# A change to a kernel

A Trainium2 kernel in raw Bass. Each change is traced through the code before it is run; then its result is given, and at the end why.

## The inputs

From the reference program:

~~~python
D_MODEL = 1024
BATCH = 1
SEQ = 256
DEPTH = 1
HEAD_DIM = 64
NSA_HEADS = 8
NSA_KV_GROUPS = 2
NSA_HPG = NSA_HEADS // NSA_KV_GROUPS
NSA_WIDTH = NSA_HEADS * HEAD_DIM
NSA_KV_COLS = NSA_KV_GROUPS * HEAD_DIM
FOX_HEADS = 8
FOX_WIDTH = FOX_HEADS * HEAD_DIM
CMP_BLOCK = 32
CMP_STRIDE = 16
CMP_HIDDEN = 256
SEL_BLOCK = 64
SEL_TOPN = 16
SEL_Q_BLOCK = 32
WINDOW = 512
Q_BLOCK = 128
N_EXPERTS = 32
TOP_K = 4
D_FF = D_MODEL
SWIGLU_LIMIT = 7.0
SWIGLU_ALPHA = 1.702
RMS_EPS = 1e-6
NEG_INF = -1e30
FORCED_SCORE = 1e9
S1 = NSA_WIDTH
S2 = S1 + 6 * NSA_KV_COLS
S3 = S2 + 3 * NSA_HEADS
S4 = S3 + 3 * FOX_WIDTH
S5 = S4 + FOX_HEADS
D_IN = S5 + 2 * D_MODEL
kernel_name = 'hybrid_nsa_fox_moe_block'
~~~

The reference program's inputs, by name, type and shape:

~~~text
x: float32 [1, 256, 1024]
g_attn: float32 [1, 1024]
w_in: float32 [1, 1024, 4896]
qn_nsa: float32 [1, 64]
kn_cmp: float32 [1, 64]
kn_sel: float32 [1, 64]
kn_win: float32 [1, 64]
pos_cmp_k: float32 [1, 32, 64]
w_ck1: float32 [1, 2048, 256]
b_ck1: float32 [1, 256]
w_ck2: float32 [1, 256, 64]
b_ck2: float32 [1, 64]
pos_cmp_v: float32 [1, 32, 64]
w_cv1: float32 [1, 2048, 256]
b_cv1: float32 [1, 256]
w_cv2: float32 [1, 256, 64]
b_cv2: float32 [1, 64]
b_nsa_gate: float32 [1, 24]
qn_fox: float32 [1, 64]
kn_fox: float32 [1, 64]
b_forget: float32 [1, 8]
w_up_nsa: float32 [1, 512, 1024]
w_up_fox: float32 [1, 512, 1024]
b_merge: float32 [1, 2048]
w_out: float32 [1, 1024, 1024]
g_mlp: float32 [1, 1024]
w_router: float32 [1, 1024, 32]
b_router: float32 [1, 32]
w_e_gate: float32 [1, 32, 1024, 1024]
b_e_gate: float32 [1, 32, 1024]
w_e_up: float32 [1, 32, 1024, 1024]
b_e_up: float32 [1, 32, 1024]
w_e_down: float32 [1, 32, 1024, 1024]
b_e_down: float32 [1, 32, 1024]
~~~

## The kernel

This version passes the check below. Parts that the changes do not touch are left out, as marked.

~~~python
from contextlib import ExitStack
import concourse.bass as bass
from concourse import mybir
ALU = mybir.AluOpType
ACT = mybir.ActivationFunctionType
F32 = mybir.dt.float32
I32 = mybir.dt.int32
AX = mybir.AxisListType
P = 128
T = 256
NT = T // P
D = 1024
KD = D // P
DH = 64
DE = DH + 1
HN = 8
G = 2
HF = 8
NC = 16
CMP_BLOCK, CMP_STRIDE = 32, 16
E = 32
C = 64
ROUNDS = T // C
TOPK = 4
EPS = 1e-6
NEG = -1e30
SCALE = DH ** -0.5
LIMIT, SWISH = 7.0, 1.702
SLOTS = 6
SLOPES = [2.0 ** (-8.0 * (h + 1) / HN) for h in range(HN)]
C_Q, C_KV = 0, 512
C_KW, C_GATE = 1024, 1280
C_FQ, C_FK, C_FV, C_FL, C_MERGE = 1304, 1816, 2328, 2840, 2848
R_GA, R_GM, R_PK, R_PV, R_BK1, R_BV1, R_BM = 0, 8, 16, 32, 48, 50, 52
R_QN, R_KC, R_KS, R_KW, R_QF, R_KF, R_ALL = 68, 69, 70, 71, 72, 73, 74
B_GATE, B_CK2, B_CV2, B_ROUTER, B_ALL = 0, 32, 96, 160, 192
def build(nc, a, out):
    with ExitStack() as ctx:
        def sb(name, shape, dt=F32):
            return ctx.enter_context(nc.sbuf_tensor(name, shape, dt))
        def sem(name):
            return ctx.enter_context(nc.semaphore(name))
        banks = [ctx.enter_context(nc.psum_tensor(f"bank{i}", [P, 512], F32)) for i in range(4)]
        bank45 = ctx.enter_context(nc.psum_tensor("bank45", [P, 2, 512], F32))
        bank67 = ctx.enter_context(nc.psum_tensor("bank67", [P, 2, 512], F32))
        PJ = [banks[0], banks[1]]
        S = [banks[2], banks[3]]
        TB = [bank45[:, 0, :], bank45[:, 1, :]]
        OB = [bank67[:, 0, :], bank67[:, 1, :]]
# ... lines 50 to 54 left out
        heads = sb("heads", [P, 7168])
        late = sb("late", [P, 4096])
        work = sb("work", [P, 2304])
        vrow = sb("vrow", [R_ALL, P])
        vcol = sb("vcol", [P, R_ALL])
        scaled = sb("scaled", [P, 18])
# ... lines 61 to 63 left out
        ident = sb("ident", [P, P])
        causal = sb("causal", [P, T])
        before = sb("before", [P, P])
# ... lines 67 to 71 left out
        cneg = sb("cneg", [P, NT, NC])
        slot_no = sb("slot_no", [P, C])
        t_pos = sb("t_pos", [P, NT])
        bias_e = sb("bias_e", [P, E, 2, KD])
        small = sb("small", [P, 640])
        route = sb("route", [P, (ROUNDS * E + 2) * 4])
        total_i = sb("total_i", [1, 2], I32)
        def tok(off, n):
            return rows[:, off:off + NT * n * DE].rearrange("p (t h d) -> p t h d", t=NT, h=n)
# ... lines 81 to 95 left out
        e_rows = late[0:E, 0:2048].rearrange("p (m n) -> p m n", m=2)
        v_block = late[:, 2560:3072].rearrange("p (h d) -> p h d", h=HN)
        mergeT = late[:, :].rearrange("p (c t) -> p c t", t=T)
        def feat(off, n):
            return heads[0:DE, off:off + n * T].rearrange("p (h t) -> p h t", t=T)
        qT, ksT, kwT = feat(0, HN), feat(2048, G), feat(2560, G)
        fqT, fkT = feat(3072, HF), feat(5120, HF)
        yT = heads[:, 0:2048].rearrange("p (k t) -> p k t", t=T)
        def hb(off, n=512):
            return heads[:, off:off + n]
        e_x, e_g, e_sig, e_u, e_h, e_yT = (hb(2048 + 512 * i).rearrange("p (k s) -> p k s", s=C) for i in range(6))
        e_y = heads[0:C, 5120:6144]
        b_down = heads[0:E, 6144:7168]
        sq = [work[:, 512 * i:512 * i + 512] for i in range(2)]
        blk = [work[:, 1024 + 512 * i:1536 + 512 * i].rearrange("p (m g i) -> p m g i", m=16, g=G) for i in range(2)]
# ... lines 111 to 113 left out
        cur = [0]
        def sm_(n, shape=None, **kw):
            v = small[:, cur[0]:cur[0] + n]
            cur[0] += n
            assert cur[0] <= 640
            return v.rearrange(shape, **kw) if shape else v
# ... lines 120 to 122 left out
        gate = sm_(48, "p (t n) -> p t n", t=NT)
# ... lines 124 to 131 left out
        now = sm_(8)
# ... lines 133 to 145 left out
        chosen = work[:, 384:448].rearrange("p (t e) -> p t e", t=NT)
        comb = work[:, 448:512].rearrange("p (t e) -> p t e", t=NT)
        hot = work[:, 512:640].rearrange("p (t s) -> p t s", t=NT)
        hotw = work[:, 640:768].rearrange("p (t s) -> p t s", t=NT)
        hotT = work[0:C, 768:1024].rearrange("p (t q) -> p t q", t=NT)
        combT = work[0:E, 1024:1280].rearrange("p (t q) -> p t q", t=NT)
        ebias = work[:, 1280:1296]
        rv0 = route[:, 0:4]
        x_in, vec_in, small_in, ebias_in, bdown_in, out_sent = map(sem, (
            "x_in", "vec_in", "small_in", "ebias_in", "bdown_in", "out_sent"))
# ... lines 156 to 159 left out
        vec_turned, vec_kept = sem("vec_turned"), sem("vec_kept")
# ... lines 161 to 174 left out
        o_turned, oT_made, up_done, y_made, out_done, x1_made = map(sem, (
            "o_turned", "oT_made", "up_done", "y_made", "out_done", "x1_made"))
        lg_done, sel_made, pos_done, route_made, comb_turned, combT_made, bd_done, bd_added = map(sem, (
            "lg_done", "sel_made", "pos_done", "route_made", "comb_turned", "combT_made", "bd_done", "bd_added"))
        hot_made, gathered, ex_made = sem("hot_made"), sem("gathered"), sem("ex_made")
        hotw_made, hotw_turned, hotT_made = sem("hotw_made"), sem("hotw_turned"), sem("hotT_made")
        half_done = {m: sem(f"expert_{m}_half_done") for m in ("gate", "up", "down")}
        mat_done = {m: sem(f"expert_{m}_done") for m in ("gate", "up", "down")}
        gate_read, g_made, sig_made, up_read, eh_made = map(sem, (
            "gate_read", "g_made", "sig_made", "up_read", "eh_made"))
        yT_kept, y_turned, y_kept, spread_done, added, rows_added = map(sem, (
            "yT_kept", "y_turned", "y_kept", "spread_done", "added", "rows_added"))
        def gain_of(r):
            return vcol[:, r:r + 1]
        UNITS = [(q_tok, qT, 2 * i, scaled[:, 16:17]) for i in range(4)] \
            + [(ks_tok, ksT, 0, gain_of(R_KS)), (kw_tok, kwT, 0, gain_of(R_KW))] \
            + [(fk_tok, fkT, 2 * i, gain_of(R_KF)) for i in range(4)] \
            + [(fq_tok, fqT, 2 * i, scaled[:, 17:18]) for i in range(4)]
        CHAIN = 4
        block = ctx.enter_context(nc.Block())
        w_in = a["w_in"][0].rearrange("(k p) n -> p k n", p=P)
        def in_cols(c0, n):
            return [(w_in[:, :, c0:c0 + n], 0, n)]
        BLOCKS = [
# ... lines 199 to 212 left out
        FIRST = (SLOTS - len(BLOCKS) % SLOTS) % SLOTS
# ... lines 214 to 225 left out
        def wait_block(eng, name):
            s, v = arrives[name]
            eng.wait_ge(ring_in[s], v)
        ex_half = {"gate": (0, 1), "up": (2, 3), "down": (4, 5)}
        ex_src = {"gate": "w_e_gate", "up": "w_e_up", "down": "w_e_down"}
        def col(ap, n):
            return ap.unsqueeze(2).to_broadcast([ap.shape[0], ap.shape[1], n])
        @block.sync
        def _(sp):
            sp.dma_start(x[:, :, :], a["x"][0].rearrange("(t p) n -> p t n", p=P)).then_inc(x_in, 16)
            for i, (name, pieces, k, n) in enumerate(BLOCKS):
                if i >= SLOTS:
                    sp.wait_ge(*freed[BLOCKS[i - SLOTS][0]])
                for src, c0, w in pieces:
                    sp.dma_start(view[name][:, :, c0:c0 + w], src).then_inc(ring_in[slot_of[name]], 16)
            def expert_loads(e, free):
                for m in ("gate", "up", "down"):
                    src = a[ex_src[m]][0, bass.ds(e, 1)] if not isinstance(e, int) else a[ex_src[m]][0, e:e + 1]
                    src = src.rearrange("o (k p) n -> p (o k) n", p=P)
                    for h in range(2):
                        s = ex_half[m][h]
                        sp.wait_ge(x_in, 16)
                        sp.wait_ge(*free(m, h))
                        sp.dma_start(ring[:, s, :].rearrange("p (k n) -> p k n", k=4),
                                     src[:, 4 * h:4 * h + 4, :]).then_inc(ring_in[s], 16)
            last = [b[0] for b in BLOCKS[-SLOTS:]]
            expert_loads(0, lambda m, h: freed[last[ex_half[m][h]]])
            with sp.Fori(1, E) as it:
                expert_loads(it, lambda m, h: ((half_done if h == 0 else mat_done)[m], it))
            sp.wait_ge(route_made, 1)
            total = sp.value_load(total_i[0:1, 0:1], min_val=E, max_val=ROUNDS * E)
            with sp.If(total > E):
                with sp.Fori(E, total) as it:
                    expert_loads(it & (E - 1), lambda m, h: ((half_done if h == 0 else mat_done)[m], it))
            sp.wait_ge(rows_added, total)
            sp.dma_start(out[0].rearrange("(t p) n -> p t n", p=P), x[:, :, :]).then_inc(out_sent, 16)
            sp.wait_ge(out_sent, 16)
        @block.gpsimd
        def _(pool):
            n = [0]
            def step(ins):
                n[0] += 1
                ins.then_inc(pool_step, 1)
                pool.wait_ge(pool_step, n[0])
            nc.gpsimd.memset(vrow[:, :], 1.0).then_inc(vrow_set, 1)
            step(nc.gpsimd.memset(minus_half, -0.5))
            step(nc.gpsimd.memset(ident[:, :], 0.0))
            nc.gpsimd.affine_select(out=ident[:, :], in_=ident[:, :], compare_op=ALU.not_equal, fill=1.0,
                                    base=0, pattern=[[-1, P]], channel_multiplier=1).then_inc(consts_made, 1)
            step(nc.gpsimd.memset(ones[:, :], 1.0))
            nc.gpsimd.affine_select(out=upto[:, :], in_=ones[:, :], compare_op=ALU.is_ge, fill=0.0,
                                    base=0, pattern=[[1, P]], channel_multiplier=-1)
            nc.gpsimd.affine_select(out=before[:, :], in_=ones[:, :], compare_op=ALU.is_gt, fill=0.0,
                                    base=0, pattern=[[1, P]], channel_multiplier=-1)
            step(nc.gpsimd.memset(causal[:, :], 0.0))
            nc.gpsimd.affine_select(out=causal[:, :], in_=causal[:, :], compare_op=ALU.is_ge, fill=NEG,
                                    base=P, pattern=[[-1, T]], channel_multiplier=1)
            nc.gpsimd.iota(t_pos[:, :], pattern=[[P, NT]], base=0, channel_multiplier=1,
                           allow_small_or_imprecise_dtypes=True)
            nc.gpsimd.iota(slot_no[:, :], pattern=[[1, C]], base=0, channel_multiplier=0,
                           allow_small_or_imprecise_dtypes=True)
            step(nc.gpsimd.memset(cmask[:, :, :], 1.0))
            step(nc.gpsimd.affine_select(out=cmask[:, :, :], in_=cmask[:, :, :], compare_op=ALU.is_ge, fill=0.0,
                                         base=1 - CMP_BLOCK, pattern=[[P, NT], [-CMP_STRIDE, NC]], channel_multiplier=1))
            nc.gpsimd.tensor_scalar(cneg[:, :, :], cmask[:, :, :], -1.0, -NEG, ALU.add, ALU.mult)
            step(nc.gpsimd.memset(spread[:, :], 0.0))
            nc.gpsimd.affine_select(out=spread[:, :].rearrange("p (h c) -> p h c", h=HN),
                                    in_=spread[:, :].rearrange("p (h c) -> p h c", h=HN),
                                    compare_op=ALU.not_equal, fill=1.0, base=0,
                                    pattern=[[0, HN], [-1, NC]], channel_multiplier=1)
            step(nc.gpsimd.memset(own_head[:, :], 1.0))
            step(nc.gpsimd.affine_select(out=own_head[:, :], in_=own_head[:, :], compare_op=ALU.is_ge, fill=0.0,
                                         base=0, pattern=[[-NC, HN]], channel_multiplier=1))
            nc.gpsimd.affine_select(out=own_head[:, :], in_=own_head[:, :], compare_op=ALU.is_ge, fill=0.0,
                                    base=NC - 1, pattern=[[NC, HN]], channel_multiplier=-1)
            nc.gpsimd.memset(blk[0], 0.0)
            nc.gpsimd.memset(blk[1], 0.0)
            for h in range(HN):
                nc.gpsimd.memset(q_tok[:, :, h, DH:DE], SLOPES[h] / SCALE)
            nc.gpsimd.memset(fq_tok[:, :, :, DH:DE], 1.0 / SCALE)
            for g in range(G):
                nc.gpsimd.iota(ck65[:, g, DH:DE], pattern=[[0, 1]], base=CMP_BLOCK - 1, channel_multiplier=CMP_STRIDE,
                               allow_small_or_imprecise_dtypes=True)
            for g in range(G):
                nc.gpsimd.iota(ks_tok[:, :, g, DH:DE], pattern=[[P, NT], [0, 1]], base=0, channel_multiplier=1,
                               allow_small_or_imprecise_dtypes=True)
                last = nc.gpsimd.iota(kw_tok[:, :, g, DH:DE], pattern=[[P, NT], [0, 1]], base=0, channel_multiplier=1,
                                      allow_small_or_imprecise_dtypes=True)
            last.then_inc(consts_made, 1)
            for i, r in enumerate([rr] + [rrq[:, 0:G]] * 4 + [rrq] * 4 + [ck_r[0:NC, :]] + [rrq] * 2 + [rr]):
                pool.wait_ge(mean_made, i + 1)
                nc.gpsimd.tensor_tensor(r, r, minus_half[0:r.shape[0], 0:r.shape[1]], ALU.pow).then_inc(inv_made, 1)
        @block.scalar
        def _(act):
            n = [0]
            def step(ins):
                n[0] += 1
                ins.then_inc(a_step, 1)
                act.wait_ge(a_step, n[0])
# ... lines 325 to 330 left out
            for r0, name in ((R_QN, "qn_nsa"), (R_KC, "kn_cmp"), (R_KS, "kn_sel"), (R_KW, "kn_win"),
                             (R_QF, "qn_fox"), (R_KF, "kn_fox")):
                act.dma_start(vrow[r0:r0 + 1, 0:DH], a[name]).then_inc(vec_in, 16)
            act.dma_start(e_rows[:, 0, :], a["b_e_gate"][0]).then_inc(ebias_in, 16)
            act.dma_start(e_rows[:, 1, :], a["b_e_up"][0]).then_inc(ebias_in, 16)
            for c0, w, name in ((B_GATE, 24, "b_nsa_gate"), (B_GATE + 24, 8, "b_forget"), (B_CK2, DH, "b_ck2"),
                                (B_CV2, DH, "b_cv2"), (B_ROUTER, E, "b_router")):
                act.dma_start(brow[:, c0:c0 + w], a[name]).then_inc(small_in, 16)
# ... lines 339 to 341 left out
            def two(ap):
                return ap.unsqueeze(2).to_broadcast([P, G, 2, DH])
            for i in range(12):
# ... lines 345 to 357 left out
                elif b == 1:
                    nc.scalar.activation(vw[:, t], ps[:, 128:256].rearrange("p (g d) -> p g d", g=G), ACT.Copy)
                    nc.scalar.activation(gates[:, t], ps[:, 256:288], ACT.Copy).then_inc(gates_kept, 1)
                    nc.scalar.activation(sq[i % 2][:, 0:P], ps[:, 0:128], ACT.Square).then_inc(proj_read_a, 1)
                    if t == 1:
                        act.wait_ge(gates_kept, 2)
                        nc.scalar.activation(gate[:, :, :], gates[:, :, 0:24], ACT.Tanh, scale=0.5).then_inc(gates_tanh, 1)
                        nc.scalar.activation(fa[:, :, :], gates[:, :, 24:32], ACT.Abs).then_inc(f_abs, 1)
                        act.wait_ge(f_abs, 1)
# ... lines 367 to 369 left out
                elif b == 5:
                    nc.scalar.activation(fv[:, t], ps[:, :].rearrange("p (h d) -> p h d", h=HF), ACT.Copy).then_inc(proj_read_a, 1)
                else:
                    nc.scalar.activation(sq[i % 2], ps[:, :], ACT.Square).then_inc(proj_read_a, 1)
# ... lines 374 to 384 left out
            for m in range(24):
# ... lines 386 to 392 left out
                if m < 16:
                    act.wait_ge(merge_done, m + 1)
                    nc.scalar.activation(mergeT[:, m, :], PJ[m % 2][:, 0:T], ACT.Tanh, scale=0.5,
                                         bias=scaled[:, m:m + 1]).then_inc(merge_made, 1)
            act.wait_ge(o_done, 3)
            act.dma_start(b_down, a["b_e_down"][0]).then_inc(bdown_in, 16)
            act.wait_ge(sel_made, 1)
            nc.scalar.activation(lg[:, :, :], lg[:, :, :], ACT.Exp).then_inc(sel_made, 1)
            def y_out(at):
                act.wait_ge(mat_done["down"], at)
                nc.scalar.activation(e_yT, banks[3][:, :].rearrange("p (k s) -> p k s", s=C), ACT.Copy).then_inc(yT_kept, 1)
                act.wait_ge(y_turned, at)
                nc.scalar.activation(e_y, bank45[0:C, :, :].rearrange("p b n -> p (b n)"), ACT.Copy).then_inc(y_kept, 1)
            def expert(it, first):
                if not first:
                    y_out(it)
                act.wait_ge(g_made, it + 1)
                nc.scalar.activation(e_sig, e_g, ACT.Sigmoid, scale=SWISH).then_inc(sig_made, 1)
                act.wait_ge(hotw_turned, it + 1)
                nc.scalar.activation(hotT, bank67[0:C, 0, 0:T].rearrange("p (t q) -> p t q", t=NT), ACT.Copy).then_inc(hotT_made, 1)
            act.wait_ge(route_made, 1)
            total = act.value_load(total_i[0:1, 0:1], min_val=E, max_val=ROUNDS * E)
            expert(0, True)
            with act.Fori(1, total) as it:
                expert(it, False)
            y_out(total)
        @block.vector
        def _(dve):
            n = [0]
            def step(ins):
                n[0] += 1
                ins.then_inc(v_step, 1)
                dve.wait_ge(v_step, n[0])
            n_inv = [0]
            def inv_rms(dst, src, width):
                nc.vector.tensor_scalar(dst, src, 1.0 / width, EPS, ALU.mult, ALU.add).then_inc(mean_made, 1)
                n_inv[0] += 1
                dve.wait_ge(inv_made, n_inv[0])
            def norm_rows(made):
                for t in range(NT):
                    step(nc.vector.tensor_tensor_reduce(xn[:, t, :], x[:, t, :], x[:, t, :], 1.0, 0.0,
                                                        ALU.mult, ALU.add, ss[:, t:t + 1]))
                inv_rms(rr, ss, D)
                for t in range(NT):
                    nc.vector.tensor_scalar(xn[:, t, :], x[:, t, :], rr[:, t:t + 1], None, ALU.mult).then_inc(made, 1)
            def keep_hT(gain_col, bank_list, turned_sem, base):
                for j in range(4):
                    dve.wait_ge(turned_sem, base + 1)
                    nc.vector.tensor_tensor(hT[:, 2 * j:2 * j + 2, :], bank_list[j][:, :].rearrange("p (k t) -> p k t", k=2),
                                            col(vcol[:, gain_col + 2 * j:gain_col + 2 * j + 2], T), ALU.mult).then_inc(hT_made, 1)
            dve.wait_ge(x_in, 16)
            norm_rows(xn_made)
            dve.wait_ge(vec_turned, 1)
            step(nc.vector.tensor_copy(vcol[:, :], TB[0][:, 0:R_ALL]))
            nc.vector.tensor_scalar(scaled[:, 0:16], vcol[:, R_BM:R_BM + 16], 0.5, None, ALU.mult)
            nc.vector.tensor_scalar(scaled[:, 16:17], vcol[:, R_QN:R_QN + 1], SCALE, None, ALU.mult)
            nc.vector.tensor_scalar(scaled[:, 17:18], vcol[:, R_QF:R_QF + 1], SCALE, None, ALU.mult)
            dve.wait_ge(vec_turned, 2)
            nc.vector.tensor_copy(bias_e[:, :, :, :].rearrange("p e m k -> p m k e"),
                                  TB[1].rearrange("p (m k e) -> p m k e", m=2, k=KD)).then_inc(vec_kept, 1)
            keep_hT(R_GA, [PJ[0], PJ[1], S[0], S[1]], xn_turned, 0)
            def head_norm(i, c0, n_heads, dst):
                ps = PJ[i % 2]
                dve.wait_ge(proj_read_a, i + 1)
                step(nc.vector.tensor_reduce(ssq[:, 0:n_heads], sq[i % 2][:, 0:n_heads * DH].rearrange("p (h d) -> p h d", d=DH),
                                             AX.X, ALU.add))
                inv_rms(rrq[:, 0:n_heads], ssq[:, 0:n_heads], DH)
                nc.vector.tensor_tensor(dst, ps[:, c0:c0 + n_heads * DH].rearrange("p (h d) -> p h d", d=DH),
                                        col(rrq[:, 0:n_heads], DH), ALU.mult).then_inc(proj_read_v, 1)
            for t in range(NT):
                head_norm(t, 256, G, ks_tok[:, t, :, 0:DH])
# ... lines 464 to 526 left out
            def keep_unit(u):
                src, dst, h0, gain = UNITS[u]
                dve.wait_ge(turned, u + 1)
                nc.vector.tensor_scalar(dst[:, h0:h0 + 2, :], TB[1][0:DE, :].rearrange("p (h t) -> p h t", h=2),
                                        gain[0:DE, :], None, ALU.mult).then_inc(kept_v, 1)
# ... lines 532 to 559 left out
            def row_max(m):
                dve.wait_ge(s_done, m + 1)
                if m >= 2:
                    dve.wait_ge(p_made, m - 1)
                b = m % 2
                nc.vector.tensor_tensor_reduce(sm[b][:, 0:P], S[b][:, 0:P], causal[:, P:T], 1.0, NEG * 2,
                                               ALU.add, ALU.max, mx[:, b, 0:1])
                step(nc.vector.tensor_tensor_reduce(sm[b][:, P:384], S[b][:, P:384], causal[:, :], 1.0, NEG * 2,
                                                    ALU.add, ALU.max, mx[:, b, 1:2]))
                nc.vector.tensor_scalar(nmx[:, b, :], mx[:, b, :], -1.0, None, ALU.mult).then_inc(s_max, 1)
            def keep_pT(m):
                dve.wait_ge(p_turned, m + 1)
                nc.vector.tensor_copy(prT[m % 2], TB[m % 2][:, 0:384]).then_inc(pT_made, 1)
# ... lines 573 to 637 left out
            step(nc.vector.reciprocal(tot[:, 6:8], tot[:, 4:6]))
            nc.vector.tensor_tensor(comb[:, :, :], comb[:, :, :], col(tot[:, 6:8], E), ALU.mult).then_inc(sel_made, 1)
            dve.wait_ge(sel_made, 3)
            dve.wait_ge(pos_done, 1)
# ... lines 642 to 661 left out
            dve.wait_ge(comb_turned, 1)
            nc.vector.tensor_copy(combT, OB[0][0:E, 0:T].rearrange("p (t q) -> p t q", t=NT)).then_inc(combT_made, 1)
            dve.wait_ge(bd_done, 1)
            for t in range(NT):
                for h in range(2):
                    last = nc.vector.tensor_tensor(x[:, t, 512 * h:512 * h + 512], x[:, t, 512 * h:512 * h + 512],
                                                   banks[2 * t + h][:, :], ALU.add)
            last.then_inc(bd_added, 1)
            def expert(it, first):
                k = [0]
                def chain(ins):
                    k[0] += 1
                    ins.then_inc(v_loop_step, 1)
                    dve.wait_ge(v_loop_step, it * CHAIN + k[0])
                e = it if isinstance(it, int) else it & (E - 1)
                rv = route[:, :].rearrange("p (s j) -> p s j", j=4)
                rcols = rv[:, it:it + 2, :] if isinstance(it, int) else rv[:, bass.ds(it, 2), :]
                chain(nc.vector.tensor_copy(now.rearrange("p (s j) -> p s j", j=4), rcols))
                bcols = bias_e[:, e:e + 1, :, :] if isinstance(e, int) else bias_e[:, bass.ds(e, 1), :, :]
                chain(nc.vector.tensor_copy(ebias, bcols.rearrange("p e m k -> p (e m k)")))
                if not first:
                    dve.wait_ge(hotw_turned, it)
                for t in range(NT):
                    last = nc.vector.tensor_scalar(hotw[:, t, :], slot_no[:, :], now[:, t:t + 1], now[:, 2 + t:3 + t], ALU.is_equal, ALU.mult)
                last.then_inc(hotw_made, 1)
                dve.wait_ge(gathered, it + 1)
                for t in range(NT):
                    last = nc.vector.tensor_scalar(hot[:, t, :], slot_no[:, :], now[:, 4 + t:5 + t], None, ALU.is_equal)
                last.then_inc(hot_made, 1)
                dve.wait_ge(mat_done["gate"], it + 1)
                nc.vector.tensor_tensor(e_g, banks[1][:, :].rearrange("p (k s) -> p k s", s=C), col(ebias[:, 0:KD], C), ALU.add).then_inc(gate_read, 1)
                dve.wait_ge(gate_read, it + 1)
                nc.vector.tensor_scalar(e_g, e_g, LIMIT, None, ALU.min).then_inc(g_made, 1)
                if not first:
                    add_rows(it - 1)
                dve.wait_ge(mat_done["up"], it + 1)
                nc.vector.tensor_tensor(e_u, banks[2][:, :].rearrange("p (k s) -> p k s", s=C), col(ebias[:, KD:2 * KD], C), ALU.add).then_inc(up_read, 1)
                dve.wait_ge(up_read, it + 1)
                chain(nc.vector.tensor_scalar(e_u, e_u, LIMIT, -LIMIT, ALU.min, ALU.max))
                dve.wait_ge(sig_made, it + 1)
                dve.wait_ge(g_made, it + 1)
                chain(nc.vector.scalar_tensor_tensor(out=e_u, in0=e_u, scalar=1.0, in1=e_g, op0=ALU.add, op1=ALU.mult))
                nc.vector.tensor_tensor(e_h, e_u, e_sig, ALU.mult).then_inc(eh_made, 1)
                keep_x(it + 1)
                assert k[0] == CHAIN
            def keep_x(i):
                dve.wait_ge(gathered, i + 1)
                nc.vector.tensor_tensor(e_x, banks[0][:, :].rearrange("p (k s) -> p k s", s=C), col(vcol[:, R_GM:R_GM + KD], C), ALU.mult).then_inc(ex_made, 1)
            def add_rows(i):
                for j in range(4):
                    t, h = j // 2, j % 2
                    dve.wait_ge(spread_done, i * 4 + j + 1)
                    ins = nc.vector.tensor_tensor(x[:, t, 512 * h:512 * h + 512], x[:, t, 512 * h:512 * h + 512],
                                                  bank67[:, j % 2, :], ALU.add)
                    if j != 2:
                        ins.then_inc(rows_added if j == 3 else added, 1)
            dve.wait_ge(route_made, 1)
            total = dve.value_load(total_i[0:1, 0:1], min_val=E, max_val=ROUNDS * E)
            for t in range(NT):
                last = nc.vector.tensor_scalar(hot[:, t, :], slot_no[:, :], rv0[:, t:t + 1], None, ALU.is_equal)
            last.then_inc(hot_made, 1)
            keep_x(0)
            expert(0, True)
            with dve.Fori(1, total) as it:
                expert(it, False)
            add_rows(dve.value_load(total_i[0:1, 1:2], min_val=E - 1, max_val=ROUNDS * E - 1))
        @block.tensor
        def _(pe):
            mm = nc.tensor.matmul
            def turn_rows(bank_list):
                for j in range(4):
                    for k in range(2):
                        for t in range(NT):
                            last = nc.tensor.transpose(bank_list[j][:, 256 * k + P * t:256 * k + P * t + P],
                                                       xn[:, t, P * (2 * j + k):P * (2 * j + k) + P], ident[:, :])
                return last
            pe.wait_ge(consts_made, 1)
            pe.wait_ge(vec_in, 16 * 13)
            nc.tensor.transpose(TB[0][:, 0:R_ALL], vrow[:, :], ident[0:R_ALL, 0:R_ALL]).then_inc(vec_turned, 1)
            pe.wait_ge(ebias_in, 32)
            for m in range(2):
                for k in range(KD):
                    c = 256 * m + E * k
                    last = nc.tensor.transpose(TB[1][:, c:c + E], e_rows[:, m, P * k:P * k + P], ident[0:E, 0:E])
            last.then_inc(vec_turned, 1)
            pe.wait_ge(xn_made, NT)
            turn_rows([PJ[0], PJ[1], S[0], S[1]]).then_inc(xn_turned, 1)
            pe.wait_ge(hT_made, 4)
            pe.wait_ge(consts_made, 2)
            pe.wait_ge(small_in, 16 * 8)
            def project(i, name, n):
                ps, t = PJ[i % 2], i % 2
                if i >= 2:
                    pe.wait_ge(proj_read_a, i - 1)
                    pe.wait_ge(proj_read_v, min(i - 1, 10))
                wait_block(pe, name)
                w = view[name]
                for k in range(KD):
                    last = mm(ps[:, 0:n], hT[:, k, P * t:P * t + P], w[:, k, :], start=(k == 0), stop=(k == KD - 1))
                if name == "kw":
                    last = mm(ps[:, 256:288], ones[0:1, :], brow[:, 0:32], start=False, stop=True, skip_group_check=True)
                last.then_inc(proj_done, 1)
# ... lines 764 to 766 left out
            project(3, "kw", 288)
            pe.wait_ge(vec_kept, 1)
            pe.wait_ge(proj_read_a, 2)
            for v in range(2):
# ... lines 771 to 808 left out
            def turn_heads(u):
                src, dst, h0, gain = UNITS[u]
                if u >= 2:
                    pe.wait_ge((kept_a, kept_v)[u % 2], u // 2)
                for h in range(2):
                    for t in range(NT):
                        last = nc.tensor.transpose(TB[u % 2][0:DE, 256 * h + P * t:256 * h + P * t + P],
                                                   src[:, t, h0 + h, :], ident[:, :])
                last.then_inc(turned, 1)
# ... lines 818 to 840 left out
            MAPS = [(qT, kwT, vw, h, h // 4) for h in range(HN)] + [(qT, ksT, vs, h, h // 4) for h in range(HN)] \
                + [(fqT, fkT, fv, h, h) for h in range(HF)]
            def scores(m):
                q, k, _, h, g = MAPS[m]
                if m >= 2:
                    pe.wait_ge(s_max, m - 1)
                mm(S[m % 2][:, 0:P], q[:, h, 0:P], k[:, g, 0:P], start=True, stop=True)
                mm(S[m % 2][:, P:384], q[:, h, P:T], k[:, g, :], start=True, stop=True).then_inc(s_done, 1)
            def turn_p(m):
                pe.wait_ge(p_made, m + 1)
                if m >= 2:
                    pe.wait_ge(pT_made, m - 1)
                for j in range(3):
                    last = nc.tensor.transpose(TB[m % 2][:, P * j:P * j + P], pr[m % 2][:, P * j:P * j + P], ident[:, :])
                last.then_inc(p_turned, 1)
# ... lines 856 to 869 left out
            def merge(c):
                name = f"merge{c // 4}"
                if c >= 2:
                    pe.wait_ge(merge_made, c - 1)
                wait_block(pe, name)
                for k in range(KD):
                    last = mm(PJ[c % 2][:, 0:T], view[name][:, k, P * (c % 4):P * (c % 4) + P], hT[:, k, :],
                              start=(k == 0), stop=(k == KD - 1))
                last.then_inc(merge_done, 1)
# ... lines 879 to 912 left out
            for half in range(2):
                wait_block(pe, f"out{half}")
                for k in range(4):
                    kk = 4 * half + k
                    pe.wait_ge(y_made, KD)
                    for t in range(NT):
                        for h in range(2):
# ... lines 920 to 934 left out
            mm(TB[1][:, 2 * E:3 * E], ones[:, :], chosen[:, 0, :], start=True, stop=False)
            mm(TB[1][:, 2 * E:3 * E], ones[:, :], chosen[:, 1, :], start=False, stop=True).then_inc(pos_done, 1)
            pe.wait_ge(sel_made, 3)
            for t in range(NT):
# ... lines 939 to 946 left out
            def gather(i):
                pe.wait_ge(hot_made, i + 1)
                for k in range(KD):
                    for t in range(NT):
                        last = mm(banks[0][:, C * k:C * k + C], xn[:, t, P * k:P * k + P], hot[:, t, :], start=(t == 0), stop=(t == NT - 1))
                last.then_inc(gathered, 1)
            def product(m, bank, rhs, it, halves=(0, 1)):
                for h in halves:
                    s = ex_half[m][h]
                    pe.wait_ge(ring_in[s], n_in[s] + 16 + it * 16)
                    w = ring[:, s, :].rearrange("p (k n) -> p k n", k=4)
                    for k in range(4):
                        for f in range(KD):
                            last = mm(bank[:, C * f:C * f + C], w[:, k, P * f:P * f + P], rhs[:, 4 * h + k, :],
                                      start=(h == 0 and k == 0 and f == 0), stop=(h == 1 and k == 3), skip_group_check=True)
                    last.then_inc((half_done, mat_done)[h][m], 1)
            def turn_y(done):
                pe.wait_ge(bd_added, 1)
                pe.wait_ge(yT_kept, done)
                for k in range(KD):
                    last = nc.tensor.transpose(bank45[0:C, k // 4, P * (k % 4):P * (k % 4) + P], e_yT[:, k, :], ident[:, :])
                last.then_inc(y_turned, 1)
            def scatter(i):
                pe.wait_ge(y_kept, i + 1)
                pe.wait_ge(hotT_made, i + 1)
                for j in range(4):
                    t, h = j // 2, j % 2
                    if j >= 2:
                        pe.wait_ge(added, i * 2 + j - 1)
                    mm(bank67[:, j % 2, :], hotT[:, t, :], e_y[:, 512 * h:512 * h + 512], start=True, stop=True).then_inc(spread_done, 1)
            def expert(it, first):
                pe.wait_ge(ex_made, it + 1)
                product("gate", banks[1], e_x, it, (0,))
                if not first:
                    turn_y(it)
                product("gate", banks[1], e_x, it, (1,))
                if not first:
                    scatter(it - 1)
                product("up", banks[2], e_x, it)
                gather(it + 1)
                if not first:
                    this_step = pe.snap(it + 1)
                pe.wait_ge(bd_added, 1)
                pe.wait_ge(hotw_made, 1 if first else this_step)
                if not first:
                    pe.wait_ge(rows_added, it)
                for t in range(NT):
                    last = nc.tensor.transpose(bank67[0:C, 0, P * t:P * t + P], hotw[:, t, :], ident[:, :])
                last.then_inc(hotw_turned, 1)
                pe.wait_ge(eh_made, it + 1)
                product("down", banks[3], e_h, it)
            pe.wait_ge(bd_added, 1)
            pe.wait_ge(route_made, 1)
            total = pe.value_load(total_i[0:1, 0:1], min_val=E, max_val=ROUNDS * E)
            last_step = pe.value_load(total_i[0:1, 1:2], min_val=E - 1, max_val=ROUNDS * E - 1)
            gather(0)
            expert(0, True)
            with pe.Fori(1, total) as it:
                expert(it, False)
            turn_y(total)
            scatter(last_step)
_INS = ['x', 'g_attn', 'w_in', 'qn_nsa', 'kn_cmp', 'kn_sel', 'kn_win', 'pos_cmp_k', 'w_ck1', 'b_ck1', 'w_ck2', 'b_ck2',
        'pos_cmp_v', 'w_cv1', 'b_cv1', 'w_cv2', 'b_cv2', 'b_nsa_gate', 'qn_fox', 'kn_fox', 'b_forget', 'w_up_nsa',
        'w_up_fox', 'b_merge', 'w_out', 'g_mlp', 'w_router', 'b_router', 'w_e_gate', 'b_e_gate', 'w_e_up', 'b_e_up',
        'w_e_down', 'b_e_down']
def kernel(**inputs):
# ... lines 1013 to 1018 left out
    for name in _INS:
        v = _np.ascontiguousarray(inputs[name])
        arrays[f"in_{name}_dram"] = v
        args[name] = nc.dram_tensor(f"in_{name}_dram", v.shape, _mybir.dt.from_np(v.dtype), kind="ExternalInput").ap()
    out = nc.dram_tensor("out_0_dram", inputs["x"].shape, _mybir.dt.float32, kind="ExternalOutput").ap()
# ... lines 1024 to 1027 left out
~~~

## The check

Each version is built for the chip and then run in the instruction-level simulator with its race detector on. The run must end, and the outputs must be finite and agree with the reference within bounds. A version can fail by a data race, a semaphore race, a deadlock, NaN or inf, wrong values, a read of memory that it has not written, or a refusal by the build. The simulator fills memory that was never written with NaN and refuses most reads of bytes that still belong to an earlier tile.

## Change 1, to the kernel above

~~~diff
--- before.py
+++ after.py
@@ -72,7 +72,6 @@
         cneg = sb("cneg", [P, NT, NC])
         slot_no = sb("slot_no", [P, C])
         t_pos = sb("t_pos", [P, NT])
-        bias_e = sb("bias_e", [P, E, 2, KD])
         small = sb("small", [P, 640])
         route = sb("route", [P, (ROUNDS * E + 2) * 4])
         total_i = sb("total_i", [1, 2], I32)
@@ -103,8 +102,9 @@
         yT = heads[:, 0:2048].rearrange("p (k t) -> p k t", t=T)
         def hb(off, n=512):
             return heads[:, off:off + n]
-        e_x, e_g, e_sig, e_u, e_h, e_yT = (hb(2048 + 512 * i).rearrange("p (k s) -> p k s", s=C) for i in range(6))
-        e_y = heads[0:C, 5120:6144]
+        e_x = hb(2048).rearrange("p (k s) -> p k s", s=C)
+        e_g, e_sig, e_u, e_h, e_y = (hb(2560 + 512 * i) for i in range(5))
+        e_hT = hb(5120).rearrange("p (k h s) -> p k h s", h=2, s=C)
         b_down = heads[0:E, 6144:7168]
         sq = [work[:, 512 * i:512 * i + 512] for i in range(2)]
         blk = [work[:, 1024 + 512 * i:1536 + 512 * i].rearrange("p (m g i) -> p m g i", m=16, g=G) for i in range(2)]
@@ -146,10 +146,10 @@
         chosen = work[:, 384:448].rearrange("p (t e) -> p t e", t=NT)
         comb = work[:, 448:512].rearrange("p (t e) -> p t e", t=NT)
         hot = work[:, 512:640].rearrange("p (t s) -> p t s", t=NT)
-        hotw = work[:, 640:768].rearrange("p (t s) -> p t s", t=NT)
-        hotT = work[0:C, 768:1024].rearrange("p (t q) -> p t q", t=NT)
-        combT = work[0:E, 1024:1280].rearrange("p (t q) -> p t q", t=NT)
-        ebias = work[:, 1280:1296]
+        hotw = work[:, 640:896].rearrange("p (t u s) -> p t u s", t=NT, u=2)
+        hotT = work[:, 896:1152].rearrange("p (t q) -> p t q", t=NT)
+        combT = work[0:E, 1152:1408].rearrange("p (t q) -> p t q", t=NT)
+        e_sel = work[0:E, 1408:1472]
         rv0 = route[:, 0:4]
         x_in, vec_in, small_in, ebias_in, bdown_in, out_sent = map(sem, (
             "x_in", "vec_in", "small_in", "ebias_in", "bdown_in", "out_sent"))
@@ -180,17 +180,17 @@
         hotw_made, hotw_turned, hotT_made = sem("hotw_made"), sem("hotw_turned"), sem("hotT_made")
         half_done = {m: sem(f"expert_{m}_half_done") for m in ("gate", "up", "down")}
         mat_done = {m: sem(f"expert_{m}_done") for m in ("gate", "up", "down")}
-        gate_read, g_made, sig_made, up_read, eh_made = map(sem, (
-            "gate_read", "g_made", "sig_made", "up_read", "eh_made"))
-        yT_kept, y_turned, y_kept, spread_done, added, rows_added = map(sem, (
-            "yT_kept", "y_turned", "y_kept", "spread_done", "added", "rows_added"))
+        g_made, sig_made, up_read, eh_made, eh_turned, ehT_made = map(sem, (
+            "g_made", "sig_made", "up_read", "eh_made", "eh_turned", "ehT_made"))
+        y_kept, spread_done, added, rows_added = map(sem, (
+            "y_kept", "spread_done", "added", "rows_added"))
         def gain_of(r):
             return vcol[:, r:r + 1]
         UNITS = [(q_tok, qT, 2 * i, scaled[:, 16:17]) for i in range(4)] \
             + [(ks_tok, ksT, 0, gain_of(R_KS)), (kw_tok, kwT, 0, gain_of(R_KW))] \
             + [(fk_tok, fkT, 2 * i, gain_of(R_KF)) for i in range(4)] \
             + [(fq_tok, fqT, 2 * i, scaled[:, 17:18]) for i in range(4)]
-        CHAIN = 4
+        CHAIN = 3
         block = ctx.enter_context(nc.Block())
         w_in = a["w_in"][0].rearrange("(k p) n -> p k n", p=P)
         def in_cols(c0, n):
@@ -331,8 +331,6 @@
             for r0, name in ((R_QN, "qn_nsa"), (R_KC, "kn_cmp"), (R_KS, "kn_sel"), (R_KW, "kn_win"),
                              (R_QF, "qn_fox"), (R_KF, "kn_fox")):
                 act.dma_start(vrow[r0:r0 + 1, 0:DH], a[name]).then_inc(vec_in, 16)
-            act.dma_start(e_rows[:, 0, :], a["b_e_gate"][0]).then_inc(ebias_in, 16)
-            act.dma_start(e_rows[:, 1, :], a["b_e_up"][0]).then_inc(ebias_in, 16)
             for c0, w, name in ((B_GATE, 24, "b_nsa_gate"), (B_GATE + 24, 8, "b_forget"), (B_CK2, DH, "b_ck2"),
                                 (B_CV2, DH, "b_cv2"), (B_ROUTER, E, "b_router")):
                 act.dma_start(brow[:, c0:c0 + w], a[name]).then_inc(small_in, 16)
@@ -396,26 +394,27 @@
                                          bias=scaled[:, m:m + 1]).then_inc(merge_made, 1)
             act.wait_ge(o_done, 3)
             act.dma_start(b_down, a["b_e_down"][0]).then_inc(bdown_in, 16)
+            act.wait_ge(y_made, KD)
+            act.dma_start(e_rows[:, 0, :], a["b_e_gate"][0]).then_inc(ebias_in, 16)
+            act.dma_start(e_rows[:, 1, :], a["b_e_up"][0]).then_inc(ebias_in, 16)
             act.wait_ge(sel_made, 1)
             nc.scalar.activation(lg[:, :, :], lg[:, :, :], ACT.Exp).then_inc(sel_made, 1)
-            def y_out(at):
-                act.wait_ge(mat_done["down"], at)
-                nc.scalar.activation(e_yT, banks[3][:, :].rearrange("p (k s) -> p k s", s=C), ACT.Copy).then_inc(yT_kept, 1)
-                act.wait_ge(y_turned, at)
-                nc.scalar.activation(e_y, bank45[0:C, :, :].rearrange("p b n -> p (b n)"), ACT.Copy).then_inc(y_kept, 1)
+            def keep_y(done):
+                act.wait_ge(mat_done["down"], done)
+                nc.scalar.activation(e_y, banks[3][:, :], ACT.Copy).then_inc(y_kept, 1)
             def expert(it, first):
                 if not first:
-                    y_out(it)
+                    keep_y(it)
                 act.wait_ge(g_made, it + 1)
                 nc.scalar.activation(e_sig, e_g, ACT.Sigmoid, scale=SWISH).then_inc(sig_made, 1)
                 act.wait_ge(hotw_turned, it + 1)
-                nc.scalar.activation(hotT, bank67[0:C, 0, 0:T].rearrange("p (t q) -> p t q", t=NT), ACT.Copy).then_inc(hotT_made, 1)
+                nc.scalar.activation(hotT, bank45[:, 1, 0:T].rearrange("p (t q) -> p t q", t=NT), ACT.Copy).then_inc(hotT_made, 1)
             act.wait_ge(route_made, 1)
             total = act.value_load(total_i[0:1, 0:1], min_val=E, max_val=ROUNDS * E)
             expert(0, True)
             with act.Fori(1, total) as it:
                 expert(it, False)
-            y_out(total)
+            keep_y(total)
         @block.vector
         def _(dve):
             n = [0]
@@ -446,10 +445,7 @@
             step(nc.vector.tensor_copy(vcol[:, :], TB[0][:, 0:R_ALL]))
             nc.vector.tensor_scalar(scaled[:, 0:16], vcol[:, R_BM:R_BM + 16], 0.5, None, ALU.mult)
             nc.vector.tensor_scalar(scaled[:, 16:17], vcol[:, R_QN:R_QN + 1], SCALE, None, ALU.mult)
-            nc.vector.tensor_scalar(scaled[:, 17:18], vcol[:, R_QF:R_QF + 1], SCALE, None, ALU.mult)
-            dve.wait_ge(vec_turned, 2)
-            nc.vector.tensor_copy(bias_e[:, :, :, :].rearrange("p e m k -> p m k e"),
-                                  TB[1].rearrange("p (m k e) -> p m k e", m=2, k=KD)).then_inc(vec_kept, 1)
+            nc.vector.tensor_scalar(scaled[:, 17:18], vcol[:, R_QF:R_QF + 1], SCALE, None, ALU.mult).then_inc(vec_kept, 1)
             keep_hT(R_GA, [PJ[0], PJ[1], S[0], S[1]], xn_turned, 0)
             def head_norm(i, c0, n_heads, dst):
                 ps = PJ[i % 2]
@@ -677,33 +673,36 @@
                 rv = route[:, :].rearrange("p (s j) -> p s j", j=4)
                 rcols = rv[:, it:it + 2, :] if isinstance(it, int) else rv[:, bass.ds(it, 2), :]
                 chain(nc.vector.tensor_copy(now.rearrange("p (s j) -> p s j", j=4), rcols))
-                bcols = bias_e[:, e:e + 1, :, :] if isinstance(e, int) else bias_e[:, bass.ds(e, 1), :, :]
-                chain(nc.vector.tensor_copy(ebias, bcols.rearrange("p e m k -> p (e m k)")))
-                if not first:
-                    dve.wait_ge(hotw_turned, it)
-                for t in range(NT):
-                    last = nc.vector.tensor_scalar(hotw[:, t, :], slot_no[:, :], now[:, t:t + 1], now[:, 2 + t:3 + t], ALU.is_equal, ALU.mult)
-                last.then_inc(hotw_made, 1)
                 dve.wait_ge(gathered, it + 1)
                 for t in range(NT):
                     last = nc.vector.tensor_scalar(hot[:, t, :], slot_no[:, :], now[:, 4 + t:5 + t], None, ALU.is_equal)
                 last.then_inc(hot_made, 1)
-                dve.wait_ge(mat_done["gate"], it + 1)
-                nc.vector.tensor_tensor(e_g, banks[1][:, :].rearrange("p (k s) -> p k s", s=C), col(ebias[:, 0:KD], C), ALU.add).then_inc(gate_read, 1)
-                dve.wait_ge(gate_read, it + 1)
-                nc.vector.tensor_scalar(e_g, e_g, LIMIT, None, ALU.min).then_inc(g_made, 1)
+                if not first:
+                    dve.wait_ge(hotw_turned, it)
+                for t in range(NT):
+                    last = nc.vector.tensor_scalar(hotw[:, t, :, :], slot_no[:, :].unsqueeze(1).to_broadcast([P, 2, C]),
+                                                   now[:, t:t + 1], now[:, 2 + t:3 + t], ALU.is_equal, ALU.mult)
+                last.then_inc(hotw_made, 1)
                 if not first:
                     add_rows(it - 1)
+                dve.wait_ge(mat_done["gate"], it + 1)
+                nc.vector.tensor_scalar(e_g, banks[1][:, :], LIMIT, None, ALU.min).then_inc(g_made, 1)
                 dve.wait_ge(mat_done["up"], it + 1)
-                nc.vector.tensor_tensor(e_u, banks[2][:, :].rearrange("p (k s) -> p k s", s=C), col(ebias[:, KD:2 * KD], C), ALU.add).then_inc(up_read, 1)
+                nc.vector.tensor_scalar(e_u, banks[2][:, :], LIMIT, -LIMIT, ALU.min, ALU.max).then_inc(up_read, 1)
                 dve.wait_ge(up_read, it + 1)
-                chain(nc.vector.tensor_scalar(e_u, e_u, LIMIT, -LIMIT, ALU.min, ALU.max))
-                dve.wait_ge(sig_made, it + 1)
                 dve.wait_ge(g_made, it + 1)
                 chain(nc.vector.scalar_tensor_tensor(out=e_u, in0=e_u, scalar=1.0, in1=e_g, op0=ALU.add, op1=ALU.mult))
+                dve.wait_ge(sig_made, it + 1)
                 nc.vector.tensor_tensor(e_h, e_u, e_sig, ALU.mult).then_inc(eh_made, 1)
+                next_sel(it, chain)
+                dve.wait_ge(eh_turned, it + 1)
+                nc.vector.tensor_copy(e_hT, bank45[:, 0, :].rearrange("p (k h s) -> p k h s", h=2, s=C)).then_inc(ehT_made, 1)
                 keep_x(it + 1)
                 assert k[0] == CHAIN
+            def next_sel(it, chain):
+                e1 = (it + 1) & (E - 1)
+                col_e = ident[0:E, e1:e1 + 1] if isinstance(e1, int) else ident[0:E, bass.ds(e1, 1)]
+                chain(nc.vector.tensor_copy(e_sel, col_e.to_broadcast([E, C])))
             def keep_x(i):
                 dve.wait_ge(gathered, i + 1)
                 nc.vector.tensor_tensor(e_x, banks[0][:, :].rearrange("p (k s) -> p k s", s=C), col(vcol[:, R_GM:R_GM + KD], C), ALU.mult).then_inc(ex_made, 1)
@@ -720,6 +719,7 @@
             for t in range(NT):
                 last = nc.vector.tensor_scalar(hot[:, t, :], slot_no[:, :], rv0[:, t:t + 1], None, ALU.is_equal)
             last.then_inc(hot_made, 1)
+            step(nc.vector.tensor_copy(e_sel, ident[0:E, 0:1].to_broadcast([E, C])))
             keep_x(0)
             expert(0, True)
             with dve.Fori(1, total) as it:
@@ -738,12 +738,6 @@
             pe.wait_ge(consts_made, 1)
             pe.wait_ge(vec_in, 16 * 13)
             nc.tensor.transpose(TB[0][:, 0:R_ALL], vrow[:, :], ident[0:R_ALL, 0:R_ALL]).then_inc(vec_turned, 1)
-            pe.wait_ge(ebias_in, 32)
-            for m in range(2):
-                for k in range(KD):
-                    c = 256 * m + E * k
-                    last = nc.tensor.transpose(TB[1][:, c:c + E], e_rows[:, m, P * k:P * k + P], ident[0:E, 0:E])
-            last.then_inc(vec_turned, 1)
             pe.wait_ge(xn_made, NT)
             turn_rows([PJ[0], PJ[1], S[0], S[1]]).then_inc(xn_turned, 1)
             pe.wait_ge(hT_made, 4)
@@ -950,22 +944,22 @@
                     for t in range(NT):
                         last = mm(banks[0][:, C * k:C * k + C], xn[:, t, P * k:P * k + P], hot[:, t, :], start=(t == 0), stop=(t == NT - 1))
                 last.then_inc(gathered, 1)
-            def product(m, bank, rhs, it, halves=(0, 1)):
+            def product(m, bank, lhs, it, halves=(0, 1)):
+                biased = m != "down"
                 for h in halves:
+                    if h == 0 and biased:
+                        for half in range(2):
+                            mm(bank[C * half:C * half + C, :], e_sel, e_rows[:, (m == "up") * 1, 512 * half:512 * half + 512],
+                               start=True, stop=False)
                     s = ex_half[m][h]
                     pe.wait_ge(ring_in[s], n_in[s] + 16 + it * 16)
                     w = ring[:, s, :].rearrange("p (k n) -> p k n", k=4)
                     for k in range(4):
-                        for f in range(KD):
-                            last = mm(bank[:, C * f:C * f + C], w[:, k, P * f:P * f + P], rhs[:, 4 * h + k, :],
-                                      start=(h == 0 and k == 0 and f == 0), stop=(h == 1 and k == 3), skip_group_check=True)
+                        kk = 4 * h + k
+                        for half in range(2):
+                            last = mm(bank[C * half:C * half + C, :], lhs(kk), w[:, k, 512 * half:512 * half + 512],
+                                      start=(kk == 0 and not biased), stop=(kk == KD - 1))
                     last.then_inc((half_done, mat_done)[h][m], 1)
-            def turn_y(done):
-                pe.wait_ge(bd_added, 1)
-                pe.wait_ge(yT_kept, done)
-                for k in range(KD):
-                    last = nc.tensor.transpose(bank45[0:C, k // 4, P * (k % 4):P * (k % 4) + P], e_yT[:, k, :], ident[:, :])
-                last.then_inc(y_turned, 1)
             def scatter(i):
                 pe.wait_ge(y_kept, i + 1)
                 pe.wait_ge(hotT_made, i + 1)
@@ -973,29 +967,31 @@
                     t, h = j // 2, j % 2
                     if j >= 2:
                         pe.wait_ge(added, i * 2 + j - 1)
-                    mm(bank67[:, j % 2, :], hotT[:, t, :], e_y[:, 512 * h:512 * h + 512], start=True, stop=True).then_inc(spread_done, 1)
+                    mm(bank67[:, j % 2, :], hotT[C * h:C * h + C, t, :], e_y[C * h:C * h + C, :], start=True, stop=True).then_inc(spread_done, 1)
+            def x_of(kk):
+                return e_x[:, kk, :]
+            def h_of(kk):
+                return e_hT[:, kk % 4, kk // 4, :]
             def expert(it, first):
                 pe.wait_ge(ex_made, it + 1)
-                product("gate", banks[1], e_x, it, (0,))
-                if not first:
-                    turn_y(it)
-                product("gate", banks[1], e_x, it, (1,))
+                product("gate", banks[1], x_of, it, (0,))
                 if not first:
                     scatter(it - 1)
-                product("up", banks[2], e_x, it)
+                product("gate", banks[1], x_of, it, (1,))
+                product("up", banks[2], x_of, it)
                 gather(it + 1)
-                if not first:
-                    this_step = pe.snap(it + 1)
-                pe.wait_ge(bd_added, 1)
-                pe.wait_ge(hotw_made, 1 if first else this_step)
-                if not first:
-                    pe.wait_ge(rows_added, it)
+                pe.wait_ge(hotw_made, it + 1)
                 for t in range(NT):
-                    last = nc.tensor.transpose(bank67[0:C, 0, P * t:P * t + P], hotw[:, t, :], ident[:, :])
+                    last = nc.tensor.transpose(bank45[:, 1, P * t:P * t + P], hotw[:, t, :, :].rearrange("p u s -> p (u s)"), ident[:, :])
                 last.then_inc(hotw_turned, 1)
                 pe.wait_ge(eh_made, it + 1)
-                product("down", banks[3], e_h, it)
+                for k in range(4):
+                    last = nc.tensor.transpose(bank45[:, 0, P * k:P * k + P], e_h[:, P * k:P * k + P], ident[:, :])
+                last.then_inc(eh_turned, 1)
+                pe.wait_ge(ehT_made, it + 1)
+                product("down", banks[3], h_of, it)
             pe.wait_ge(bd_added, 1)
+            pe.wait_ge(ebias_in, 32)
             pe.wait_ge(route_made, 1)
             total = pe.value_load(total_i[0:1, 0:1], min_val=E, max_val=ROUNDS * E)
             last_step = pe.value_load(total_i[0:1, 1:2], min_val=E - 1, max_val=ROUNDS * E - 1)
@@ -1003,7 +999,6 @@
             expert(0, True)
             with pe.Fori(1, total) as it:
                 expert(it, False)
-            turn_y(total)
             scatter(last_step)
 _INS = ['x', 'g_attn', 'w_in', 'qn_nsa', 'kn_cmp', 'kn_sel', 'kn_win', 'pos_cmp_k', 'w_ck1', 'b_ck1', 'w_ck2', 'b_ck2',
         'pos_cmp_v', 'w_cv1', 'b_cv1', 'w_cv2', 'b_cv2', 'b_nsa_gate', 'qn_fox', 'kn_fox', 'b_forget', 'w_up_nsa',
~~~

### Trace

1. Hunks in order.
 - `bias_e` removed from SBUF.
 - `heads` views: `e_x` 2048:2560, `e_g` 2560, `e_sig` 3072, `e_u` 3584, `e_h` 4096, `e_y` 4608:5120, `e_hT` 5120:5632. `b_down` stays at 6144.
 - `work` views: `hotw` 640:896, `hotT` 896:1152 on 128 partitions, `combT` 1152:1408, `e_sel` 1408:1472 on 32 partitions.
 - Semaphores: `gate_read`, `yT_kept`, `y_turned` go; `eh_turned`, `ehT_made` come; `CHAIN` 4 to 3.
 - ACT: `e_rows` DMAs move after `y_made`; `keep_y` reads `banks[3]`; `hotT` comes from bank 5.
 - DVE: `vec_kept` moves to the last `scaled` write; expert order changes; `next_sel` is new.
 - PE: bias transposes go; `product` is turned round; `scatter` uses 64-row operands; `e_h` is transposed through bank 4.

2. Prologue. Is anything left waiting for the second `vec_turned`? The printed waiter `dve.wait_ge(vec_turned, 2)` is removed with its increment. `vec_kept` is now on the third `scaled` write, after the stepped `vcol` copy, so the read of TB[0] is finished when PE passes `pe.wait_ge(vec_kept, 1)`. TB[1] has no early contents to protect. Closed on the printed lines.

3. `e_rows` lies in `late[0:E, 0:2048]`, under `mergeT`. ACT now waits `y_made` 8, the same value that PE uses to start the output projection, before both DMAs. ACT has issued every merge tanh by then, and y can depend only on ACT work earlier than this wait, so no cycle shows. PE waits `ebias_in` 32 (two DMAs of 16) before `gather(0)`. The lines making y and any later user of `late` are left out; the printed ones show no other writer after y.

4. Arithmetic of `product`. For kk = 0..7, lhs is `e_x[:, kk, :]`, [128, 64], and the moving slice is [128, 512], so the output is [64, 512] at partitions 0 or 64. The columns are 512·half onward. Bias: `e_sel` [32, 64] is column e of the identity repeated, so its product with `e_rows[:, m, 512*half:...]` is that expert's bias on every slot. K is 32 on both operands, base partition 0. Legal shapes, 512 fp32 in one bank.

5. Two groups are open in one bank, partitions 0:64 and 64:128. Does the second `start=True` clear the first? The Trainium skill's PSUM page gives the zero region as bank × quadrants written: quadrants 0,1 against 2,3. Gate: bias starts both, kk=0..7 adds without start. Down: start at kk=0 for each half. The bits stay apart. `skip_group_check` is dropped; whether the group check tracks groups by partition is not in these lines, but the groups share no bytes and no zero region.

6. Down input. The transpose of `e_h[:, 128k:128k+128]` puts column 64h+s of block k at feature 512h+128k+p. `e_hT[:, kk % 4, kk // 4, :]` for kk=5 takes k=1, h=1: feature 640 = 128·5. Correct. kk=0 and 7 give 0 and 896.

7. Scatter: `hotw` holds two copies of 64 slots, so its transpose has slots at partitions 0:64 and 64:128. `hotT[64h:64h+64, t]` meets `e_y[64h:...]`, both on the same partitions. Could row tiles 0 and 64 collide in a bank? h = j % 2 and the bank is `bank67[:, j % 2]`, so each row tile keeps its own bank. Closed by that index.

8. `bank67` reuse without the removed `rows_added` wait. Within scatter(i), j=2 waits `added` 2i+1 and j=3 waits 2i+2. For scatter(i+1), j=0: DVE runs `add_rows(i)` in expert(i+1) before `eh_made` i+2, and PE waits that value before its down product, ahead of scatter(i+1). For i=0 this is `eh_made` 2. Ordered. For scatter(0), `bd_added` 1 at the PE head, on a later DVE instruction, covers DVE's earlier reads of that bank, such as the `combT` copy.

9. Banks 4 and 5. PE writes bank 5 in step it after scatter(it-1), which waited `hotT_made` it, so ACT's previous read is over. Bank 4 is next written after `ehT_made` from the previous step. First trip: route data must be complete before `route_made`, which PE waits for. ACT on bank 5 and DVE on bank 4 are different banks. No collision.

10. Banks 1 and 2: bias matmuls now precede the ring wait. Are the previous reads done? DVE waits `g_made` and `up_read` before `eh_made`, which PE took in the preceding step. Bank 3: scatter(it-1) waits `y_kept` it before down(it). Bank 0: PE waits `ex_made` it+1 before gather(it+1).

11. SBUF overwrites. `e_sel` is rewritten after `mat_done["up"]` it+1, past both bias reads, and PE reads it again after `ex_made`, issued after the chained copy. Values: step before expert 0 gives 0; it=0 gives 1, it=31 gives 0. `e_hT`: the write in step it+1 follows `eh_turned`, on transposes after the previous down matmuls; the skill's TensorE page says matmuls complete in program order. `e_y`: `keep_y(it)` waits down it, later than scatter(it-2). `hotT`: ACT waits `hotw_turned` it+1, after scatter(it-1). `e_g` next write follows `sig_made`. `hotw` waits `hotw_turned` it.

12. Counts and cycle. Chain calls: `now`, the (u+1)·g op, `next_sel`: three. Trip 1 waits 4, 5, 6. The clipped `e_u` is read after `up_read`. First trip: DVE makes hot, hotw, waits gate; PE does gate, up, gather(1) with `hot_made` 2 present, then transposes. Trip it: DVE waits spread_done 4·it before gate, while PE scatters after only half the gate, needing y_kept from ACT and the two `added` signals; none needs a later DVE signal. Final: `keep_y(total)`, then scatter(last_step), then add_rows. No cycle.

13. Operand legality. DVE instructions take one PSUM input each; PSUM writes by DVE/ACT are absent. `e_sel` source is a [32,1] broadcast with a register column, a form like the former `bias_e` slice. `ident` reached DVE through the PE transpose that waited `consts_made`. `work` users on left-out lines cannot be checked against 1296:1472.

14. Weighing: the riskiest access is PE's first write of `bank67` in each scatter after dropping `rows_added`, closed by `pe.wait_ge(eh_made, it + 1)` following `add_rows` on DVE. Residual doubt is the group check with two open partition halves and hidden users of `late` and `work`. The forecast is a pass.

Verdict before the run: it passes the check (chance of passing: 82 in 100).

### Result

The version passed the check.

## Why change 1 passed

A near version deadlocked:

~~~text
DeadlockException: Deadlock detected!
simulate(): machine quiescent with 12 timeline(s) still parked — deadlock:
  Core 0: PE waits for DVE, DVE waits for PE.
  The program has branches, so an instruction said to be still to come may never run.
  Core 0: PE is stuck at I-2395 (Matmult, kernel.py:970): added (Sem200) is 0 and must be >= 1. DVE I-1171 (TensorTensor, kernel.py:713) would add 1, but comes 2 instructions after I-1163, where DVE is stuck; 3 more instructions would add to it.
[cut]
~~~

From that version to this one:

~~~diff
--- before.py
+++ after.py
@@ -684,8 +684,8 @@
                                                    now[:, t:t + 1], now[:, 2 + t:3 + t], ALU.is_equal, ALU.mult)
                 last.then_inc(hotw_made, 1)
+                if not first:
+                    add_rows(it - 1)
                 dve.wait_ge(mat_done["gate"], it + 1)
                 nc.vector.tensor_scalar(e_g, banks[1][:, :], LIMIT, None, ALU.min).then_inc(g_made, 1)
-                if not first:
-                    add_rows(it - 1)
                 dve.wait_ge(mat_done["up"], it + 1)
                 nc.vector.tensor_scalar(e_u, banks[2][:, :], LIMIT, -LIMIT, ALU.min, ALU.max).then_inc(up_read, 1)
~~~

The easiest place to break was the order between PE's `scatter(it - 1)` and DVE's `add_rows(it - 1)`. The change moves `scatter` between the two halves of the gate product, so PE raises `mat_done["gate"]` only after the scatter. The scatter's third matmul waits on `added`, and `add_rows` supplies that. DVE must therefore run `add_rows(it - 1)` before `dve.wait_ge(mat_done["gate"], it + 1)`, and this version does.

The near version had `add_rows` after that wait and the gate clamp. Its message shows PE at a Matmult with `added` 0 where 1 is needed: `i * 2 + j - 1` with i=0, j=2, so step it=1. DVE is stuck at I-1163, two instructions before I-1171, which would add 1. I-1163 is likely the gate clamp waiting for `mat_done["gate"]` 2. PE would raise that only after the second gate half, behind the scatter.

In the old kernel `scatter(it - 1)` followed both gate halves, so `add_rows` could safely follow the gate wait. In the new order `add_rows` needs `spread_done` up to 4·it. The scatter supplies it from `y_kept` it, `hotT_made` it and the `added` signals of the same `add_rows`.

The rule, taken from the code and the message: a wait must not precede, on its own engine, the increment that its producer needs.

The trace in hindsight. Step 12 decided the case: it placed `spread_done` 4·it "before gate" on DVE and found PE scattering "after only half the gate", with no later DVE signal needed. Step 14 instead named the reuse of `bank67` as the riskiest access. Its closure in step 8 recounts correctly: `eh_made` i+2 follows `add_rows(i)`, giving 2 for i=0. The pass settles, for the build and simulator, the doubt about the group check with two partition halves and the doubt about users of `late` and `work`. It settles nothing for the chip. Steps 3 and 13 left hidden users open because their lines are left out, and said so.

To carry over. When a consumer step moves between two halves of a producer on one engine, list the other engine's waits that stand ahead of the signals this step needs, and check that none of them waits for the second half.
